# A change to a kernel

A Trainium2 kernel in raw Bass. Each change is traced through the code before it is run; then its result is given, and at the end why.

## The inputs

From the reference program:

~~~python
D_MODEL = 1024
BATCH = 1
SEQ = 512
DEPTH = 2
HEAD_DIM = 64
SWA_HEADS = 8
SWA_KV_HEADS = 2
SWA_WINDOW = 128
SWA_BLOCK = SWA_WINDOW
RWKV_HEADS = 8
RWKV_DIM = RWKV_HEADS * HEAD_DIM
RWKV_W_LORA = 64
RWKV_A_LORA = 64
RWKV_G_LORA = 128
RWKV_GN_EPS = 64e-5
NSA_HEADS = 16
NSA_KV_HEADS = 4
CMP_LEN = 32
CMP_STRIDE = 16
CMP_HIDDEN = 256
SEL_LEN = 64
N_SEL = 8
NSA_WINDOW = 256
NSA_QBLOCK = 64
N_BRANCH = 3
D_FF = 2816
CONV_WIDTH = 3
NORM_EPS = 1e-6
N_EVEN = (DEPTH + 1) // 2
N_ODD = DEPTH // 2
SWA_Q_COLS = SWA_HEADS * HEAD_DIM
SWA_KV_COLS = SWA_KV_HEADS * HEAD_DIM
SWA_COLS = SWA_Q_COLS + 2 * SWA_KV_COLS
RWKV_SPLITS = (RWKV_DIM, RWKV_DIM, RWKV_DIM, RWKV_W_LORA, RWKV_A_LORA, RWKV_G_LORA)
RWKV_COLS = sum(RWKV_SPLITS)
HY_COLS = SWA_COLS + RWKV_COLS
HY_OUT = SWA_Q_COLS + RWKV_DIM
NSA_KV_COLS = NSA_KV_HEADS * HEAD_DIM
NSA_SPLITS = (NSA_HEADS * HEAD_DIM,) + (NSA_KV_COLS,) * 6 + (NSA_HEADS * N_BRANCH,)
NSA_COLS = sum(NSA_SPLITS)
DEPTH_2 = 1
def setup_inputs(seed=0):
    out = dict(first_inputs(seed))
    for name, value in second_inputs(seed + 1).items():
        if name != "x":
            out[name + "_2"] = value
    return out
def setup_inputs(seed=0):
    import zlib
    import numpy as np
    out = dict(_drawn_inputs(seed))
    spreads = {}
    factors = {'swa_sinks': 3.041,
     'rwkv_ln_b': 4.396,
     'nsa_cmp_pos_k': 8.0,
     'ffn_conv_b': 6.283,
     'ffn1_norm_pre_2': 3.357,
     'ffn1_norm_post_2': 4.923,
     'mix_norm_post_2': 2.749,
     'rel_bias_table_2': 3.701,
     'lru_b_x_2': 8.0,
     'lru_b_a_2': 23.339,
     'ffn2_norm_pre_2': 4.065,
     'ffn2_norm_post_2': 6.075}
    for name, (base, spread) in spreads.items():
        noise = np.random.default_rng([zlib.crc32(name.encode()), seed]).standard_normal(out[name].shape)
        drawn = base * np.exp(spread * noise) if base else spread * noise
        out[name] = __import__('jax').numpy.asarray(drawn.astype(out[name].dtype))
    for name, factor in factors.items():
        out[name] = (out[name] * factor).astype(out[name].dtype)
    return out
~~~

## The kernel

This version passes the check below. Parts that the changes do not touch are left out, as marked.

~~~python
from contextlib import ExitStack
import numpy as np
import concourse.bass as bass
from concourse import mybir
F32 = mybir.dt.float32
F32R = mybir.dt.float32r
ALU = mybir.AluOpType
ACT = mybir.ActivationFunctionType
AX = mybir.AxisListType
P = 128
T = 512
D = 1024
KD = D // P
D_FF = 2816
KF = D_FF // P
EPS = 1e-6
UB = 8
SLOTS = 6
# ... lines 19 to 24 stand in the diff
    def __init__(self, k, name, parts, banks=None):
        self.banks, self.bank_wait = [], []
        for t in range(len(parts)):
            bank = banks[t % len(banks)] if banks else (k.tiles + t) % BANKS
            self.banks.append(bank)
            self.bank_wait.append(k.last_tile.get(bank, 0))
            k.last_tile[bank] = k.tiles + t + 1
        self.w = k.w[name]
        self.parts = parts
        self.tiles = len(parts)
        self.u0, self.n0 = k.units, k.tiles
        self.at, self.tile_mm = [], []
        self.ends = set()
        b = 0
        blocks = sum(kt for kt, _, _ in parts)
        for kt, _, _ in parts:
# ... lines 41 to 53 left out
    def unit(self, t, kk):
        return self.u0 + (self.at[t] + kk) // UB
# ... lines 56 to 61 left out
class Kit:
# ... lines 63 to 68 left out
        self.phases = []
# ... lines 70 to 72 left out
    def span(self, name, n):
        base = self.counts.get(name, 0)
        self.counts[name] = base + n
        return base
    def v(self, name, t=0, n=1):
        c = self.cols[name]
        return self.vec[:, c + t:c + t + n]
    def bank(self, g, t):
        return self.psum[:, g.banks[t]]
# ... lines 82 to 93 left out
    def dve_prepare(self, dve, upto):
        while self.dve_unit < min(upto, self.units):
            u = self.dve_unit
            dve.wait_ge(self.hi_done, u + 1)
            dve.tensor_tensor(self.w_lo[u % SLOTS][:], self.raw[u % SLOTS][:], self.w_hi[u % SLOTS][:].bitcast(F32),
                              ALU.subtract).then_inc(self.lo_done, 1)
            self.dve_unit += 1
    def act_ahead(self, act, g, t):
        self.act_prepare(act, g.last_unit(t) + 1 + AHEAD)
    def dve_ahead(self, dve, g, t):
        self.dve_prepare(dve, g.last_unit(t) + 1 + AHEAD)
    def weights(self, g, t, kk):
        u, c = g.unit(t, kk), (g.at[t] + kk) % UB * P
        return self.w_hi[u % SLOTS][:, c:c + P], self.w_lo[u % SLOTS][:, c:c + P]
    def wait_bank(self, pe, g, t):
        if g.bank_wait[t]:
            pe.wait_ge(self.bank_free, g.bank_wait[t])
    def pe_block(self, pe, g, t, kk):
        kt, x_hi, x_lo = g.parts[t]
        bank, (hi, lo) = self.bank(g, t), self.weights(g, t, kk)
        if kk == 0:
            self.wait_bank(pe, g, t)
        if kk == 0 or (g.at[t] + kk) % UB == 0:
            pe.wait_ge(self.lo_done, g.unit(t, kk) + 1)
        pe.matmul(bank[:], hi, x_hi[:, kk], start=kk == 0, stop=False)
        pe.matmul(bank[:], hi, x_lo[:, kk], start=False, stop=False)
        mm = pe.matmul(bank[:], lo, x_hi[:, kk], start=False, stop=kk == kt - 1)
        if g.at[t] + kk in g.ends:
            mm.then_inc(self.mm, 1)
    def pe_tile(self, pe, g, t, wait_k=None):
        for kk in range(g.parts[t][0]):
# ... lines 125 to 154 stand in the diff
        for _ in range(n):
            pe.matmul(bank[:, 0:P], self.ones[:], self.ones[:], start=True, stop=True)
    def tile_ready(self, eng, g, t):
        eng.wait_ge(self.mm, g.tile_mm[t])
    def tile_kept(self, eng, g, t):
        eng.wait_ge(self.bank_free, g.n0 + t + 1)
def no_part(*_):
    pass
class Phase:
    def __init__(self, act=no_part, pool=no_part, pe=no_part, dve=no_part):
        self.act, self.pool, self.pe, self.dve = act, pool, pe, dve
class Boundary:
    def __init__(self, k, gain, sem, first=None):
        self.k, self.gain, self.first = k, gain, first
# ... lines 169 to 201 stand in the diff
        dve.wait_ge(self.squared, self.event * KD + t + 1)
        if t == 1:
            dve.tensor_tensor(k.acc[:], k.sq[0][:], k.sq[1][:], ALU.add).then_inc(k.x_summed, 1)
# ... lines 205 to 299 stand in the diff
        sem(f"up_{n}") for n in ("first", "tap1", "tap2", "opened", "scaled", "high", "low"))
    n0 = k.span("up", KF)
    v0 = k.span("up_conv", KF) if conv else 0
    c, h_hi, h_lo, pre = mem.c, mem.h_hi, mem.h_lo, k.sq
    def act(act):
        for p in range(KF):
            k.act_ahead(act, g, 2 * p)
            k.tile_kept(act, g, 2 * p)
            if conv:
                act.activation(c[p % 2][:], pre[p % 2][:], ACT.Identity, bias=k.v(conv + "_b", p),
                               scale=k.v(conv + "_w2", p)).then_inc(first, 1)
            else:
                act.activation(c[p % 2][:], pre[p % 2][:], ACT.Silu).then_inc(opened, 1)
            k.act_ahead(act, g, 2 * p + 1)
# ... lines 314 to 318 left out
    def dve(dve):
        norm.rn_ready(dve)
        for p in range(KF):
            gate, val = k.bank(g, 2 * p), k.bank(g, 2 * p + 1)
            k.dve_ahead(dve, g, 2 * p)
            k.tile_ready(dve, g, 2 * p)
            dve.tensor_tensor(pre[p % 2][:], gate[:], k.rn[:], ALU.mult).then_inc(k.bank_free, 1)
            if conv:
                dve.wait_ge(first, v0 + p + 1)
                dve.scalar_tensor_tensor(out=c[p % 2][:, 1:T], in0=pre[p % 2][:, 0:T - 1], scalar=k.v(conv + "_w1", p),
                                         in1=c[p % 2][:, 1:T], op0=ALU.mult, op1=ALU.add).then_inc(tap1, 1)
                dve.wait_ge(tap1, v0 + p + 1)
                dve.scalar_tensor_tensor(out=c[p % 2][:, 2:T], in0=pre[p % 2][:, 0:T - 2], scalar=k.v(conv + "_w0", p),
                                         in1=c[p % 2][:, 2:T], op0=ALU.mult, op1=ALU.add).then_inc(tap2, 1)
            k.dve_ahead(dve, g, 2 * p + 1)
            dve.wait_ge(opened, n0 + p + 1)
            dve.tensor_tensor(c[p % 2][:], c[p % 2][:], k.rn[:], ALU.mult).then_inc(scaled, 1)
            k.tile_ready(dve, g, 2 * p + 1)
            dve.wait_ge(scaled, n0 + p + 1)
# ... lines 338 to 344 stand in the diff
    g = Product(k, down, plain(KD, KF, mem.h_hi, mem.h_lo))
    return residual(k, g, mem.m, gain_post, gain_next, sem, h_ready), g
HD = 64
CH = 64
TT = T // P
DECAY = float(np.exp(-0.5))
# ... lines 351 to 353 left out
def hybrid_input(k, name, z, keep_scale, mu, mem, sem, norm, const_ready):
    g = Product(k, name, plain(20, KD, k.x_hi, k.x_lo))
    kept, mixed, low, lora, sig, sqk, ssk, normc, lnn, inv, cum, prev, exps, own, rk, bs, bon, b2 = (
        sem(f"rw_{n}") for n in ("kept", "mixed", "low", "lora", "sig", "sqk", "ssk", "normc", "lnn", "inv",
                                 "cum", "prev", "exps", "own", "rk", "bs", "bon", "b2"))
    zr, zk, zv = (z[:, 6 + 4 * j:10 + 4 * j] for j in range(3))
    square = (k.acc, k.r)
    one, two = k.psum[:, 6], k.psum[:, 7]
    def act(act):
        for i in range(20):
# ... lines 364 to 382 left out
            if 10 <= i < 14:
                t = i - 10
                act.wait_ge(normc, t + 1)
                act.activation(mem.a[:, t], mem.a[:, t], ACT.Ln).then_inc(lnn, 1)
                act.wait_ge(lnn, t + 1)
                act.activation(mem.a[:, t], mem.a[:, t], ACT.Exp, scale=-0.5).then_inc(inv, 1)
            if 10 <= i < 14:
                t = i - 10
                act.wait_ge(cum, t + 1)
                act.activation(mem.e1[:, t], mem.l[:, t], ACT.Exp, scale=-DECAY).then_inc(exps, 1)
                act.wait_ge(prev, t + 1)
                act.activation(mem.ld[:, t], mem.ld[:, t], ACT.Exp, scale=-DECAY).then_inc(exps, 1)
                act.wait_ge(exps, 3 * t + 1)
                act.activation(mem.l[:, t], mem.l[:, t], ACT.Exp, scale=DECAY).then_inc(exps, 1)
            if HY_ORDER[i] >= 6:
# ... lines 398 to 404 stand in the diff
                c = slice(t * P, (t + 1) * P)
                if t == 0:
                    pe.wait_ge(mem.loaded, 32)
                    pe.wait_ge(low, 1)
                else:
                    pe.wait_ge(sig, 2 * t)
# ... lines 411 to 517 left out
        self.at = {s: n for n, s in enumerate(self.steps)}
# ... lines 519 to 525 left out
def rwkv_core(k, z, mem, before, sem):
# ... lines 527 to 529 left out
    low, high = slice(0, HD), slice(HD, P)
# ... lines 531 to 540 left out
    def pe(pe):
# ... lines 542 to 549 left out
        def square(db, lhs, rhs):
            for hh in range(8):
                for c in range(2):
                    mm = pe.matmul(db[halves[c], 0, hh * HD:(hh + 1) * HD], block(lhs, c, hh), block(rhs, c, hh), start=True, stop=True)
            mm.then_inc(made, 1)
# ... lines 555 to 765 left out
class RecurrentOut:
    STEPS = (("mean", 0), ("mean", 1), ("var", 0), ("mean", 2), ("var", 1), ("mean", 3), ("var", 2), ("gate", 0), ("var", 3),
             ("gate", 1), ("gate", 2), ("gate", 3))
    def __init__(self, k, mem, before, bonus_done, sem):
        self.k, self.mem, self.before, self.bonus_done = k, mem, before, bonus_done
        self.mean, self.centred, self.squared, self.var, self.root, self.own, self.gated, self.opened, self.high, self.low = (
            sem(f"gn_{n}") for n in ("mean", "centred", "squared", "var", "root", "own", "gated", "opened", "high", "low"))
        self.bank = k.psum[:, 7]
# ... lines 774 to 861 left out
        self.group, self.scores, self.items, self.blocks, self.last = group, scores, items, blocks, last
# ... lines 863 to 865 left out
def paired_attention(k, mem, groups, parts, before, sem, head, guest=None):
    score, low, prob, turned, copied, mixed, taken, own, back, high, lowered = (
        sem(f"pa_{n}") for n in ("score", "low", "prob", "turned", "copied", "mixed", "taken", "own", "back", "high", "lowered"))
    score_bank = ((k.psum[:, 0], k.psum[:, 1]), (k.psum[:, 2], k.psum[:, 3]))
    turn_bank, out_bank = (k.psum[:, 4], k.psum[:, 5]), (k.psum[:, 6],) if guest else (k.psum[:, 6], k.psum[:, 7])
    N, G = len(parts), len(groups)
# ... lines 872 to 874 left out
    ends = {part.group: p for p, part in enumerate(parts) if part.last}
# ... lines 876 to 880 left out
        for n, (_, _, _, place) in enumerate(part.blocks):
# ... lines 882 to 891 left out
    s0, l0, p0 = k.span("pa_score", N), k.span("pa_low", sum(len(x.items) for x in parts)), k.span("pa_prob", sum(len(x.items) for x in parts) + (2 * G if sinks else 0))
    t0, c0 = k.span("pa_turned", sum(len(c) for c in chunks)), k.span("pa_copied", sum(len(c) for c in chunks))
# ... lines 894 to 975 left out
    def act(act):
# ... lines 977 to 979 left out
        def exps(p):
# ... lines 981 to 990 left out
            if sinks:
                for half in range(2):
                    i = base - l0 + half
                    act.activation(mem.es[:, i:i + 1], groups[parts[p].group].sinks[half], ACT.Exp, scale=-1.0,
                                   bias=mem.mn[:, i:i + 1]).then_inc(prob, 1)
# ... lines 996 to 1076 left out
    k.phases.append(Phase(pe=pe, act=act, dve=dve))
def turn_values(k, pieces, before, sem, spread=None):
    turned, kept = sem("values_turned"), sem("values_kept")
    n0 = k.values_turned
# ... lines 1081 to 1083 left out
        for n, (sources, _) in enumerate(pieces):
# ... lines 1085 to 1113 left out
    k.phases.append(Phase(dve=sinks, pool=clear))
    groups, parts = [], []
# ... lines 1116 to 1136 left out
NG, NH = 4, 16
NC = (T - 32) // 16 + 1
# ... lines 1139 to 1141 left out
SEGS, SEG = NG * T // 16, T // 16
def nsa_input(k, z, mem, dram, sem, norm):
    g = Product(k, "nsa_in", plain(21, KD, k.x_hi, k.x_lo))
    hidden, opened, made, kept, gates_turned, gates_open, valid, cleared = (
# ... lines 1146 to 1151 left out
    def act(act):
        for i in range(21):
# ... lines 1154 to 1163 left out
            if i in (7, 13):
# ... lines 1165 to 1171 left out
                for ft in range(2):
                    act.activation(mem.hid[:, s, ft], seg[:, ft], ACT.Gelu_apprx_tanh,
                                   bias=mem.hb[:, s, ft:ft + 1]).then_inc(opened, 1)
            if i == 9:
                act.wait_ge(made, 1)
                for at in (0, NC + T):
                    act.activation(mem.keys[:, :, at:at + NC], two[:, 0:64].rearrange("p (a n) -> p a n", a=2)[:, :, 0:NC],
                                   ACT.Copy).then_inc(kept, 1)
            if i in (10, 12):
                for t in (i - 10, i - 9):
                    act.wait_ge(made, 2 + t)
                    act.activation(mem.vt[t][:].rearrange("p (s v) -> p s v", v=HD + 1)[:, :, 0:HD],
                                   turns[t].rearrange("p (s v) -> p s v", v=HD), ACT.Copy).then_inc(kept, 1)
            if i == 14:
                act.wait_ge(gates_turned, 1)
                act.activation(mem.gates[:], two.rearrange("p (t n) -> p t n", t=TT)[:, :, 0:3 * NH], ACT.Sigmoid).then_inc(gates_open, 1)
            if i == 16:
                act.wait_ge(made, 6)
                act.wait_ge(cleared, 3)
                for half in range(2):
                    r = slice(half * 32, half * 32 + NC)
# ... lines 1193 to 1199 stand in the diff
                if s == 0:
                    pe.wait_ge(loaded_k, 16 * 5)
                    pe.wait_ge(cleared, 5)
                else:
                    pe.wait_ge(loaded_v, 16)
                    pe.wait_ge(kept, 6)
# ... lines 1206 to 1242 left out
    def dve(dve):
        norm.rn_ready(dve)
        for i in range(21):
            k.dve_ahead(dve, g, i)
            if i == 15:
                dve.wait_ge(gates_open, 1)
                g0 = mem.gates[:, 0].rearrange("p (h b) -> p h b", b=3)[:, :, 0]
                dve.tensor_scalar(g0, g0, k.first_block[:, 0:1], None, ALU.mult).then_inc(valid, 1)
            k.tile_ready(dve, g, i)
            f = NSA_ORDER[i]
            out, product, factor = mem.keys[:, f - ZKW, NC:NC + T] if f in (ZKW, ZKW + 1) else z[:, f], k.bank(g, i)[:], k.rn[:]
            if ZKC <= f < ZKC + 4:
                out = out.rearrange("p (b n) -> p n b", b=16)
                product, factor = (x.rearrange("p (n b) -> p n b", b=16) for x in (product, factor))
            dve.scalar_tensor_tensor(out=out, in0=product, scalar=k.v("scale1", f), in1=factor,
                                     op0=ALU.mult, op1=ALU.mult).then_inc(k.bank_free, 1)
    def pool(pool):
# ... lines 1260 to 1262 left out
        for half in range(2):
# ... lines 1264 to 1273 left out
        for s in range(2):
            pool.wait_ge(moved[s], 64)
            last = mem.wide[s][:].rearrange("p (c b n) -> p c b n", c=NG, b=16)[:, NG - 1, :, SEG - 1]
# ... lines 1277 to 1282 left out
    k.phases.append(Phase(act=act, pe=pe, dve=dve, pool=pool))
# ... lines 1284 to 1296 left out
def nsa(k, z, mem, ready, sem, head):
    V, least = HD + 1, 3.0e38
    groups, parts = [], []
    for pair in range(2):
        for j in range(4):
            for t in range(TT):
                w0 = max(t - 2, 0)
                nw, ns = (t - w0 + 1) * P, (t + 1) * P
                first, at_comp, at_local = (0, 0, NC) if t < TT - 1 else (NC + w0 * P, nw, 0)
# ... lines 1306 to 1334 left out
def lru_input(k, name, mem, sem, norm):
    g = Product(k, name, plain(KD, KD, k.x_hi, k.x_lo), range(BANKS))
    first, tap1, tap2, tap3, sp = (sem(f"lru_{n}") for n in ("first", "tap1", "tap2", "tap3", "sp"))
    c = mem.lru_small
    def act(act):
# ... lines 1340 to 1344 left out
        for t in range(KD):
            k.act_ahead(act, g, t)
            k.tile_kept(act, g, t)
            act.activation(mem.xc[:, t], k.sq[t % 2][:], ACT.Identity, bias=k.v("lconv_b", t),
                           scale=k.v("lconv_w3", t)).then_inc(first, 1)
    def dve(dve):
        norm.rn_ready(dve)
        for t in range(KD):
            k.dve_ahead(dve, g, t)
            k.tile_ready(dve, g, t)
            dve.tensor_tensor(k.sq[t % 2][:], k.bank(g, t)[:], k.rn[:], ALU.mult).then_inc(k.bank_free, 1)
            for d, (before, after) in enumerate(((first, tap1), (tap1, tap2), (tap2, tap3)), 1):
                dve.wait_ge(before, t + 1)
                dve.scalar_tensor_tensor(out=mem.xc[:, t, d:T], in0=k.sq[t % 2][:, 0:T - d], scalar=k.v(f"lconv_w{3 - d}", t),
                                         in1=mem.xc[:, t, d:T], op0=ALU.mult, op1=ALU.add).then_inc(after, 1)
        dve.wait_ge(sp, 3)
        dve.tensor_scalar(c[:, 1], k.v("a_param", 0, KD), -1.0, 0.0, ALU.mult, ALU.max).then_inc(sp, 1)
        dve.wait_ge(sp, 4)
        dve.tensor_tensor(c[:, 1], c[:, 1], c[:, 0], ALU.add).then_inc(sp, 1)
# ... lines 1364 to 1370 stand in the diff
        self.k, self.mem, self.source, self.dram = k, mem, source, dram
        self.tap3, self.sp = sem("lru_tap3"), sem("lru_sp")
        self.pair, self.gx, self.ga, self.ex, self.th, self.own, self.q, self.root, self.b, self.h = (
            sem(f"lru_{n}") for n in ("pair", "gx", "ga", "ex", "th", "own", "q", "root", "b", "h"))
        self.picked, self.made, self.written = sem("rel_picked"), sem("rel_made"), sem("rel_written")
        self.ones = sem("dl_ones")
# ... lines 1377 to 1411 left out
    def act(self, act, h):
# ... lines 1413 to 1423 left out
        if h in (9, 16):
# ... lines 1425 to 1427 left out
            first = 0 if h == 9 else 4
# ... lines 1429 to 1433 left out
    def dve(self, dve, h):
        if h == 1:
            mem, half = self.mem, SKEW // 2
            dve.wait_ge(self.picked, 1)
            for j, bank in enumerate((3, 7)):
                dve.tensor_tensor(mem.rv[:, j * half:(j + 1) * half], mem.rmask[:, j * half:(j + 1) * half],
                                  self.k.psum[0:12, bank, 0:half], ALU.subtract).then_inc(self.made, 1)
        if 11 <= h < 15:
            self.squares(dve, h - 11)
# ... lines 1443 to 1481 left out
class Dilated:
    VALUES = {0: 0, 1: 1, 2: 2}
    SCORES = {0: 0, 3: 1, 5: 2, 7: 3}
    TURNS = {3: (0, 0), 5: (1, 0), 6: (1, 1), 8: (2, 0), 9: (2, 1), 10: (3, 0), 11: (3, 1), 12: (3, 2)}
# ... lines 1486 to 1507 left out
    def pe(self, pe, h):
        k, mem, s, z = self.k, self.mem, self.s, self.z
        if h - 1 in self.TURNS:
            t, c = self.TURNS[h - 1]
            n, blocks, first, last = self.chunks[(t, c)]
# ... lines 1513 to 1539 left out
        if h in self.TURNS:
            t, c = self.TURNS[h]
            n, blocks, _, _ = self.chunks[(t, c)]
# ... lines 1543 to 1630 left out
        for half in range(2):
# ... lines 1632 to 1643 left out
    def dve(dve):
        for i in range(g.tiles):
            k.dve_ahead(dve, g, i)
            pieces.dve(dve, 2 * i)
            pieces.dve(dve, 2 * i + 1)
            if s == 1:
                scan.tail_dve(dve, i)
            k.tile_ready(dve, g, i)
            dve.scalar_tensor_tensor(out=mem.z[s % 2][:, i], in0=k.bank(g, i)[:], scalar=k.v("scale2", i), in1=k.rn[:],
                                     op0=ALU.mult, op1=ALU.mult).then_inc(k.bank_free, 1)
    k.phases.append(Phase(act=act, pe=lambda pe: hosted_pe(k, pe, g, pieces), dve=dve, pool=scan.pool if s == 0 else no_part))
# ... lines 1655 to 1657 left out
    opened, product, high, low = (sem(f"rec_{n}") for n in ("opened", "product", "high", "low"))
# ... lines 1659 to 1667 left out
    def dve(dve):
        scan.done(dve)
        for t in range(KD):
            k.dve_ahead(dve, g, t)
            pieces.dve(dve, 2 * t)
            pieces.dve(dve, 2 * t + 1)
            k.tile_ready(dve, g, t)
            dve.tensor_tensor(mem.c[t % 2][:], k.bank(g, t)[:], k.rn[:], ALU.mult).then_inc(k.bank_free, 1)
            dve.wait_ge(opened, t + 1)
            dve.tensor_tensor(k.ht[t % 2][:], mem.c[t % 2][:], mem.h[:, t], ALU.mult).then_inc(product, 1)
            dve.wait_ge(high, t + 1)
            dve.tensor_tensor(mem.rec_lo[:, t], k.ht[t % 2][:], mem.rec_hi[:, t].bitcast(F32), ALU.subtract).then_inc(low, 1)
    k.phases.append(Phase(act=act, pe=lambda pe: hosted_pe(k, pe, g, pieces), dve=dve))
    return lambda eng: eng.wait_ge(low, KD)
def blend(k, mem, attended, recurred, sem):
    at, rec, h = (4, mem.at_hi, mem.at_lo), (KD, mem.rec_hi, mem.rec_lo), (KD, k.x_hi, k.x_lo)
    g = Product(k, "blend", [at, h, rec, h] * KD)
    opened, summed, high, low = (sem(f"bl_{n}") for n in ("opened", "summed", "high", "low"))
# ... lines 1686 to 1701 left out
    def dve(dve):
        for f in range(KD):
            for b in range(2):
                gate = 4 * f + 2 * b + 1
                k.dve_ahead(dve, g, gate)
                k.tile_ready(dve, g, gate)
                dve.tensor_tensor(mem.c[b][:], k.bank(g, gate)[:], k.rn[:], ALU.mult).then_inc(gated, 1)
                dve.wait_ge(opened, 2 * f + b + 1)
                dve.tensor_tensor(k.ht[b][:], mem.c[b][:], k.bank(g, gate - 1)[:], ALU.mult).then_inc(k.bank_free, 2)
            k.tile_kept(dve, g, 4 * f + 3)
            if f:
                dve.wait_ge(low, f)
            dve.tensor_tensor(k.r[:], k.ht[0][:], k.ht[1][:], ALU.add).then_inc(summed, 1)
            dve.wait_ge(high, f + 1)
            dve.tensor_tensor(mem.m_lo[:, f], k.r[:], mem.m_hi[:, f].bitcast(F32), ALU.subtract).then_inc(low, 1)
    k.phases.append(Phase(act=act, pe=pe, dve=dve))
# ... lines 1718 to 1757 left out
def build(nc, dram, cols, ccols, out):
    names = {}
    with ExitStack() as ctx:
        def sem(name):
            if name not in names:
                names[name] = ctx.enter_context(nc.semaphore(name))
            return names[name]
        def sb(name, shape, dt=F32, stack=ctx):
            return stack.enter_context(nc.sbuf_tensor(name, shape, dt))
# ... lines 1767 to 1780 left out
        k.sq = [sb(f"sq{j}", [P, T]) for j in range(2)]
        k.ht = [sb(f"ht{j}", [P, T]) for j in range(2)]
        k.acc, k.ln, k.r, k.rn = (sb(n, [P, T]) for n in ("acc", "ln", "r", "rn"))
        k.ones, k.mean, k.gn_eps, k.keep_scale = sb("ones", [P, P]), sb("mean", [P, P]), sb("gn_eps", [P, 1]), sb("keep_scale", [P, 20])
        k.eps = sb("eps", [P, 1])
# ... lines 1786 to 1790 left out
        k.stat_bank, k.warm_bank = psum[:, 6], psum[:, 7]
        k.raw_in = [sem(f"raw_in{j}") for j in range(SLOTS)]
        k.hi_done, k.lo_done, k.mm, k.bank_free = sem("hi_done"), sem("lo_done"), sem("mm"), sem("bank_free")
        k.x_updated, k.x_hi_done, k.x_lo_done, k.x_summed, k.x_stat = (
            sem(n) for n in ("x_updated", "x_hi_done", "x_lo_done", "x_summed", "x_stat"))
        loaded, loaded_const, set_up, stored = sem("loaded"), sem("loaded_const"), sem("set_up"), sem("stored")
# ... lines 1797 to 1799 left out
        N = Memory()
# ... lines 1801 to 1805 left out
        k.x_hi = sb("x_hi", [P, KD, T], F32R)
        k.x_lo = sb("x_lo", [P, KD, T], F32R)
# ... lines 1808 to 1835 left out
        with ExitStack() as s:
# ... lines 1837 to 1849 left out
            with ExitStack() as s2:
                last = [sb(f"dil_last{j}", [P, T], stack=s2) for j in range(7)]
# ... lines 1852 to 1885 left out
        def wait_x(eng, t):
            if t == 0:
                eng.wait_ge(loaded, 16)
            eng.wait_ge(x_in[t // 2], 32)
        norm = first_norm(k, "mix_pre0", sem, wait_x)
# ... lines 1891 to 1898 left out
        k.phases.append(Phase(act=load_late))
# ... lines 1900 to 1905 left out
        k.phases.append(Phase(pool=clear))
# ... lines 1907 to 1916 left out
        head = EarlyHead(k, g, (4, 5, 6, 7, 0, 1, 2, 3), hybrid_ready)
        swa(k, z0, S, core.done, sem, head, rout)
        norm = residual(k, g, mix_m, "mix_post0", "ffn_pre0", sem, head=head)
        norm, ffn0 = feed_forward(k, "up0", "down0", ffn, norm, "ffn_post0", "mix_pre1", sem, "conv0")
        nsa_in, load_nsa, nsa_ready = nsa_input(k, z1, N, dram, sem, norm)
        g = Product(k, "nsa_out", plain(KD, KD, k.x_hi, k.x_lo), range(BANKS))
        head = EarlyHead(k, g, range(KD), lambda pe, kk: pe.wait_ge(heads_done, 4 + kk + 1))
        nsa(k, z1, N, nsa_ready, sem, head)
        norm = residual(k, g, mix_m, "mix_post1", "ffn_pre1", sem, head=head)
        norm, _ = feed_forward(k, "up1", "down1", ffn, norm, "ffn_post1", "f1_pre", sem, "conv1")
        norm, ffn_end = feed_forward(k, "f1up", "f1down", ffn, norm, "f1_post", "mix_pre2", sem)
# ... lines 1928 to 1935 left out
        k.phases.append(Phase(act=load_lru))
# ... lines 1937 to 1945 left out
        norm = residual(k, g, ffn.m, "mix_post2", "f2_pre", sem, merged_done)
        last, _ = feed_forward(k, "f2up", "f2down", ffn, norm, "f2_post", None, sem)
        block = ctx.enter_context(nc.Block())
        @block.sync
        def _(sp):
            sp.dma_start(vec[:], dram["in_vec"]).then_inc(loaded, 16)
            k.sp_units(sp, 0, SLOTS)
            sp.dma_start(const[:], dram["in_const"]).then_inc(loaded_const, 16)
            sp.dma_start(L0.wa2[:], dram["in_wa2"]).then_inc(L0.loaded, 16)
            sp.dma_start(L0.keep[:], dram["c_keep"]).then_inc(L0.loaded, 16)
            k.sp_units(sp, SLOTS, nsa_in.u0 + SLOTS)
# ... lines 1957 to 1966 stand in the diff
                act.dma_start(k.x[:, t], dram["in_x"][:, t]).then_inc(x_in[t // 2], 16)
# ... lines 1968 to 1977 stand in the diff
                ph.pool(pool)
        @block.tensor
        def _(pe):
            pe.wait_ge(set_up, 4)
            for ph in k.phases:
                ph.pe(pe)
        @block.vector
        def _(dve):
            dve.memset(k.ones[:], 1.0).then_inc(set_up, 1)
            dve.memset(k.mean[:], 1.0 / D).then_inc(set_up, 1)
            dve.memset(k.eps[:], EPS).then_inc(set_up, 1)
# ... lines 1989 to 1999 left out
def kernel(**inputs):
# ... lines 2001 to 2003 left out
    def blocks(w):
        K, N = w.shape
# ... lines 2006 to 2008 left out
    def tiles(w):
        return in_units(blocks(w).reshape(-1, P, P))
    def interleave(u, v):
        K, N = u.shape
# ... lines 2013 to 2053 left out
    half = np.arange(P)[:, None] // HD
# ... lines 2055 to 2070 left out
        c, at = {}, 0
# ... lines 2072 to 2098 left out
~~~

## The check

Each version is built for the chip and then run in the instruction-level simulator with its race detector on. The run must end, and the outputs must be finite and agree with the reference within bounds. A version can fail by a data race, a semaphore race, a deadlock, NaN or inf, wrong values, a read of memory that it has not written, or a refusal by the build. The simulator fills memory that was never written with NaN and refuses most reads of bytes that still belong to an earlier tile.

## Change 1, to the kernel above

~~~diff
--- before.py
+++ after.py
@@ -19,6 +19,8 @@
 AHEAD = 4
 BANKS = 6
 HEADS_OUT = 4
+HALVED = 2
+ALL, TOKENS = slice(0, T), (slice(0, T // 2), slice(T // 2, T))
 LN_EXP = "natural_log_exp_and_others"
 BIG = 1.0e30
 class Product:
@@ -125,30 +127,54 @@
             if wait_k:
                 wait_k(pe, kk)
             self.pe_block(pe, g, t, kk)
-    def pe_head(self, pe, g, event):
+    def pe_half_block(self, pe, g, t, kk, bank, half):
+        kt, x_hi, x_lo = g.parts[t]
+        (hi, lo), c = self.weights(g, t, kk), TOKENS[half]
+        if half == 0:
+            if kk == 0:
+                self.wait_bank(pe, g, t)
+            if kk == 0 or (g.at[t] + kk) % UB == 0:
+                pe.wait_ge(self.lo_done, g.unit(t, kk) + 1)
+        pe.matmul(bank[:, c], hi, x_hi[:, kk, c], start=kk == 0, stop=False)
+        pe.matmul(bank[:, c], hi, x_lo[:, kk, c], start=False, stop=False)
+        mm = pe.matmul(bank[:, c], lo, x_hi[:, kk, c], start=False, stop=kk == kt - 1)
+        if half == 1 and g.at[t] + kk in g.ends:
+            mm.then_inc(self.mm, 1)
+        return mm
+    def pe_head(self, pe, g, norm):
         kt, x_hi, x_lo = g.parts[0]
-        for kk in range(kt + 1):
-            if kk < kt:
-                pe.wait_ge(self.x_hi_done, event * KD + kk + 1)
-                for t in range(HEADS_OUT):
-                    hi, lo = self.weights(g, t, kk)
-                    if kk == 0:
-                        self.wait_bank(pe, g, t)
-                        pe.wait_ge(self.lo_done, g.unit(t, 0) + 1)
-                    pe.matmul(self.bank(g, t)[:], hi, x_hi[:, kk], start=kk == 0, stop=False)
-                    pe.matmul(self.bank(g, t)[:], lo, x_hi[:, kk], start=False, stop=False)
-            if kk == kt:
-                pe.wait_ge(self.x_summed, (event + 1) * (KD - 1))
-                pe.matmul(self.stat_bank[:], self.mean[:], self.acc[:], start=True, stop=True).then_inc(self.x_stat, 1)
-            if kk >= 1:
-                pe.wait_ge(self.x_lo_done, event * KD + kk)
-                for t in range(HEADS_OUT):
-                    hi, _ = self.weights(g, t, kk - 1)
-                    mm = pe.matmul(self.bank(g, t)[:], hi, x_lo[:, kk - 1], start=False, stop=kk == kt)
-                    if kk == kt:
-                        mm.then_inc(self.mm, 1)
-    def pe_normed(self, pe, g, event):
-        self.pe_head(pe, g, event)
+        last = len(norm.pieces) - 1
+        def high(n):
+            kk, c = norm.pieces[n]
+            pe.wait_ge(self.x_hi_done, norm.hi0 + n + 1)
+            for t in range(HEADS_OUT):
+                hi, lo = self.weights(g, t, kk)
+                if n == 0:
+                    self.wait_bank(pe, g, t)
+                    pe.wait_ge(self.lo_done, g.unit(t, 0) + 1)
+                    if t == HEADS_OUT // 2:
+                        norm.last_stat(pe)
+                pe.matmul(self.bank(g, t)[:, c], hi, x_hi[:, kk, c], start=n == 0, stop=False)
+                pe.matmul(self.bank(g, t)[:, c], lo, x_hi[:, kk, c], start=False, stop=False)
+        def low(n):
+            kk, c = norm.pieces[n]
+            pe.wait_ge(self.x_lo_done, norm.lo0 + n + 1)
+            for t in range(HEADS_OUT):
+                hi, _ = self.weights(g, t, kk)
+                mm = pe.matmul(self.bank(g, t)[:, c], hi, x_lo[:, kk, c], start=False, stop=n == last)
+                if n == last:
+                    mm.then_inc(self.mm, 1)
+        for n in range(last + 1):
+            if norm.halved and n == norm.halved:
+                low(n - 1)
+            high(n)
+            if n >= 1 and n != norm.halved:
+                low(n - 1)
+        pe.wait_ge(self.x_summed, (norm.event + 1) * (KD - 1))
+        pe.matmul(self.stat_bank[:], self.mean[:], self.acc[:], start=True, stop=True).then_inc(self.x_stat, 1)
+        low(last)
+    def pe_normed(self, pe, g, norm):
+        self.pe_head(pe, g, norm)
         for t in range(HEADS_OUT, g.tiles):
             self.pe_tile(pe, g, t)
     def warm(self, pe, bank, n):
@@ -169,33 +195,51 @@
         self.event = k.span("boundaries", 1)
         self.term, self.squared, self.root = sem("x_term"), sem("x_squared"), sem("x_root")
         self.next_unit = k.units
-        self.held = k.ht if gain else k.ht + k.sq
-        self.updates = 0 if first else k.span("x_updates", KD)
-        self.terms = 0 if first else k.span("x_terms", KD)
-    def wait_x(self, eng, t):
+        self.halved = 0 if first else HALVED if gain else KD
+        self.pieces = [(t, half) for half in TOKENS for t in range(self.halved)] + [(t, ALL) for t in range(self.halved, KD)]
+        self.held = k.ht if gain else k.ht + k.sq[:1]
+        n = len(self.pieces)
+        self.hi0, self.lo0 = k.span("x_hi", n if gain else 0), k.span("x_lo", n if gain else 0)
+        self.updates = 0 if first else k.span("x_updates", n)
+        self.terms = 0 if first else k.span("x_terms", n)
+    def wait_x(self, eng, n):
         if self.first:
-            self.first(eng, t)
+            self.first(eng, n)
         else:
-            eng.wait_ge(self.k.x_updated, self.updates + t + 1)
+            eng.wait_ge(self.k.x_updated, self.updates + n + 1)
+    def high(self, act, n):
+        k, (t, c) = self.k, self.pieces[n]
+        self.wait_x(act, n)
+        act.activation(k.x_hi[:, t, c], k.x[:, t, c], ACT.Copy, scale=k.v(self.gain, t)).then_inc(k.x_hi_done, 1)
+    def square(self, act, t):
+        k = self.k
+        if t >= 2:
+            act.wait_ge(k.x_summed, self.event * (KD - 1) + max(1, t - 2))
+        act.activation(k.sq[t % 2][:], k.x[:, t], ACT.Square).then_inc(self.squared, 1)
     def act(self, act):
-        k, n0 = self.k, self.event * KD
+        k, late = self.k, self.halved
+        for n in range(late, 2 * late):
+            self.high(act, n)
         for t in range(KD):
-            self.wait_x(act, t)
-            act.activation(k.x_hi[:, t], k.x[:, t], ACT.Copy, scale=k.v(self.gain, t)).then_inc(k.x_hi_done, 1)
+            if t >= late:
+                self.high(act, t + late)
             if t == 0 and self.first:
                 k.act_prepare(act, HEADS_OUT)
-            if t >= 2:
-                act.wait_ge(k.x_summed, self.event * (KD - 1) + max(1, t - 2))
-            act.activation(k.sq[t % 2][:], k.x[:, t], ACT.Square).then_inc(self.squared, 1)
+            if not late:
+                self.square(act, t)
+            elif t >= 1:
+                self.square(act, t - 1)
+        if late:
+            self.square(act, KD - 1)
         k.act_prepare(act, self.next_unit + SLOTS)
         act.wait_ge(k.x_stat, self.event + 1)
         act.activation(k.ln[:], k.stat_bank[:], ACT.Ln, bias=k.eps[:, 0:1]).then_inc(self.root, 1)
         act.wait_ge(self.root, 2 * self.event + 1)
         act.activation(k.rn[:], k.ln[:], ACT.Exp, scale=-0.5).then_inc(self.root, 1)
-    def low(self, dve, t):
-        k = self.k
-        dve.wait_ge(k.x_hi_done, self.event * KD + t + 1)
-        dve.scalar_tensor_tensor(out=k.x_lo[:, t], in0=k.x[:, t], scalar=k.v(self.gain, t), in1=k.x_hi[:, t].bitcast(F32),
+    def low(self, dve, n):
+        k, (t, c) = self.k, self.pieces[n]
+        dve.wait_ge(k.x_hi_done, self.hi0 + n + 1)
+        dve.scalar_tensor_tensor(out=k.x_lo[:, t, c], in0=k.x[:, t, c], scalar=k.v(self.gain, t), in1=k.x_hi[:, t, c].bitcast(F32),
                                  op0=ALU.mult, op1=ALU.subtract).then_inc(k.x_lo_done, 1)
     def add_square(self, dve, t):
         k, s0 = self.k, self.event * (KD - 1)
@@ -205,95 +249,156 @@
         elif t > 1:
             dve.wait_ge(k.x_summed, s0 + t - 1)
             dve.tensor_tensor(k.acc[:], k.acc[:], k.sq[t % 2][:], ALU.add).then_inc(k.x_summed, 1)
-    def update(self, dve, m, t):
-        k = self.k
-        if t >= 4:
-            dve.wait_ge(k.x_updated, self.updates + t - 3)
-        dve.tensor_tensor(self.held[t % len(self.held)][:], m[:, t], k.r[:], ALU.mult).then_inc(self.term, 1)
-    def add(self, dve, t):
-        k = self.k
-        dve.wait_ge(self.term, self.terms + t + 1)
-        dve.tensor_tensor(k.x[:, t], k.x[:, t], self.held[t % len(self.held)][:], ALU.add).then_inc(k.x_updated, 1)
-    def dve(self, dve, m=None):
-        if m is not None:
-            self.update(dve, m, 0)
+    def update(self, dve, m, n):
+        k, (t, c), deep = self.k, self.pieces[n], len(self.held)
+        if n >= deep:
+            dve.wait_ge(k.x_updated, self.updates + n - deep + 1)
+        dve.tensor_tensor(self.held[n % deep][:, c], m[:, t, c], k.r[:, c], ALU.mult).then_inc(self.term, 1)
+    def add(self, dve, n):
+        k, (t, c) = self.k, self.pieces[n]
+        dve.wait_ge(self.term, self.terms + n + 1)
+        dve.tensor_tensor(k.x[:, t, c], k.x[:, t, c], self.held[n % len(self.held)][:, c], ALU.add).then_inc(k.x_updated, 1)
+    def dve(self, dve):
         for t in range(KD):
-            if m is None:
-                self.first(dve, t)
-            else:
-                self.add(dve, t)
-                if t + 1 < KD:
-                    self.update(dve, m, t + 1)
+            self.first(dve, t)
             if t >= 1:
                 self.low(dve, t - 1)
                 self.add_square(dve, t - 1)
-            if t == 0 and self.first:
+            if t == 0:
                 self.k.dve_prepare(dve, HEADS_OUT)
         self.low(dve, KD - 1)
         self.add_square(dve, KD - 1)
         self.k.dve_prepare(dve, self.next_unit + SLOTS)
+    def dve_halved(self, dve, m, second_half, roots):
+        late, n = self.halved, len(self.pieces)
+        roots(dve, 0)
+        for j in range(late):
+            self.update(dve, m, j)
+            self.add(dve, j)
+        for j in range(late - 1):
+            self.low(dve, j)
+        second_half(dve)
+        self.low(dve, late - 1)
+        roots(dve, 1)
+        self.update(dve, m, late)
+        for j in range(late, n):
+            self.add(dve, j)
+            if j + 1 < n:
+                self.update(dve, m, j + 1)
+            if j > late:
+                self.low(dve, j - 1)
+            if j - late > late:
+                self.add_square(dve, j - late - 1)
+        self.low(dve, n - 1)
+        self.add_square(dve, KD - 2)
+        self.add_square(dve, KD - 1)
+        self.k.dve_prepare(dve, self.next_unit + SLOTS)
+    def dve_last(self, dve, m, second_half, roots):
+        roots(dve, 0)
+        for n in range(2 * KD):
+            if n == 1:
+                second_half(dve)
+            if n == KD:
+                roots(dve, 1)
+            self.update(dve, m, n)
+            self.add(dve, n)
     def rn_ready(self, eng):
         eng.wait_ge(self.root, 2 * self.event + 2)
 def first_norm(k, gain, sem, wait_x):
     b = Boundary(k, gain, sem, wait_x)
+    b.last_stat = no_part
     k.phases.append(Phase(act=b.act, dve=b.dve))
     return b
 def residual(k, g, m, gain_post, gain_pre, sem, wait_input=None, head=None):
-    squared, summed, stat, root, kept = (sem(f"post_{n}") for n in ("squared", "summed", "stat", "root", "kept"))
+    squared, summed, stat, root, half_done = (sem(f"post_{n}") for n in ("squared", "summed", "stat", "root", "half_done"))
     e = k.span("post_events", 1)
-    n0, s0 = e * KD, e * (KD - 2)
-    b = Boundary(k, gain_pre, sem) if gain_pre else None
-    last = Boundary(k, None, sem) if not gain_pre else None
+    n0, s0, c0, r0 = e * (KD + 1), e * (KD - 2), 2 * e, 4 * e
+    b = Boundary(k, gain_pre, sem)
+    t, kt = KD - 1, g.parts[KD - 1][0]
+    banks = (k.bank(g, t), k.warm_bank)
     def act(act):
-        for t in range(KD):
-            k.act_ahead(act, g, t)
-            if t == KD - 1:
-                act.preload_act_table_set(LN_EXP)
-            k.tile_ready(act, g, t)
-            if t >= 2:
-                act.wait_ge(summed, s0 + max(1, t - 2))
-            act.activation(k.sq[t % 2][:], k.bank(g, t)[:], ACT.Square).then_inc(squared, 1)
-        act.wait_ge(stat, e + 1)
-        act.activation(k.ln[:], k.stat_bank[:], ACT.Ln, bias=k.eps[:, 0:1]).then_inc(root, 1)
-        act.wait_ge(root, 2 * e + 1)
-        act.activation(k.r[:], k.ln[:], ACT.Exp, scale=-0.5).then_inc(root, 1)
-        if b:
+        for i in range(KD - 1):
+            k.act_ahead(act, g, i)
+            k.tile_ready(act, g, i)
+            if i >= 2:
+                act.wait_ge(summed, s0 + max(1, i - 2))
+            act.activation(k.sq[i % 2][:], k.bank(g, i)[:], ACT.Square).then_inc(squared, 1)
+        k.act_ahead(act, g, t)
+        act.preload_act_table_set(LN_EXP)
+        def half_root(half):
+            c = TOKENS[half]
+            act.wait_ge(stat, c0 + half + 1)
+            act.activation(k.ln[:, c], k.stat_bank[:, c], ACT.Ln, bias=k.eps[:, 0:1]).then_inc(root, 1)
+            act.wait_ge(root, r0 + 2 * half + 1)
+            act.activation(k.r[:, c], k.ln[:, c], ACT.Exp, scale=-0.5).then_inc(root, 1)
+        act.wait_ge(summed, s0 + t - 2)
+        act.wait_ge(half_done, e + 1)
+        act.activation(k.sq[t % 2][:, TOKENS[0]], banks[0][:, TOKENS[0]], ACT.Square).then_inc(squared, 1)
+        half_root(0)
+        if gain_pre:
+            b.high(act, 0)
+        k.tile_ready(act, g, t)
+        act.activation(k.sq[t % 2][:, TOKENS[1]], banks[1][:, TOKENS[1]], ACT.Square).then_inc(squared, 1)
+        if gain_pre:
+            for n in range(1, HALVED):
+                b.high(act, n)
+        half_root(1)
+        if gain_pre:
             b.act(act)
+    def first_stat(pe):
+        pe.wait_ge(squared, n0 + KD)
+        pe.matmul(k.stat_bank[:, TOKENS[0]], k.mean[:], k.sq[t % 2][:, TOKENS[0]], start=False, stop=True).then_inc(stat, 1)
+    def last_stat(pe):
+        pe.wait_ge(squared, n0 + KD + 1)
+        pe.matmul(k.stat_bank[:, TOKENS[1]], k.mean[:], k.sq[t % 2][:, TOKENS[1]], start=False, stop=True).then_inc(stat, 1)
     def pe(pe):
-        for t in range(HEADS_OUT if head else 0, KD - 1):
-            k.pe_tile(pe, g, t, wait_input if t == 0 else None)
-        t, kt = KD - 1, g.parts[KD - 1][0]
-        for kk in range(kt - 1):
-            k.pe_block(pe, g, t, kk)
-        pe.wait_ge(summed, s0 + KD - 2)
-        pe.matmul(k.stat_bank[:], k.mean[:], k.acc[:], start=True, stop=False)
-        k.pe_block(pe, g, t, kt - 1)
-        k.warm(pe, k.warm_bank, 3)
-        pe.wait_ge(squared, n0 + KD)
-        pe.matmul(k.stat_bank[:], k.mean[:], k.sq[t % 2][:], start=False, stop=True).then_inc(stat, 1)
-        k.warm(pe, k.warm_bank, 16)
+        for i in range(HEADS_OUT if head else 0, KD - 1):
+            k.pe_tile(pe, g, i, wait_input if i == 0 else None)
+        at = g.at[t]
+        firsts = [0] + [kk for kk in range(1, kt) if (at + kk) % UB == 0]
+        for first, end in zip(firsts, firsts[1:] + [kt]):
+            for half in range(2):
+                for kk in range(first, end):
+                    if kk == kt - 1 and half == 0:
+                        pe.wait_ge(summed, s0 + KD - 2)
+                        pe.matmul(k.stat_bank[:, TOKENS[0]], k.mean[:], k.acc[:, TOKENS[0]], start=True, stop=False)
+                    if kk == kt - 5 and half == 1:
+                        first_stat(pe)
+                    if kk == kt - 1 and half == 1:
+                        pe.wait_ge(root, r0 + 1)
+                        pe.matmul(k.stat_bank[:, TOKENS[1]], k.mean[:], k.acc[:, TOKENS[1]], start=True, stop=False)
+                    mm = k.pe_half_block(pe, g, t, kk, banks[half], half)
+                    if half == 0 and kk == kt - 1:
+                        mm.then_inc(half_done, 1)
+        if not gain_pre:
+            last_stat(pe)
     def dve(dve):
-        for t in range(KD):
-            k.dve_ahead(dve, g, t)
-            dve.wait_ge(squared, n0 + t + 1)
-            if t == 1:
+        for i in range(KD - 1):
+            k.dve_ahead(dve, g, i)
+            dve.wait_ge(squared, n0 + i + 1)
+            if i == 1:
                 dve.tensor_tensor(k.acc[:], k.sq[0][:], k.sq[1][:], ALU.add).then_inc(summed, 1)
-            elif 1 < t < KD - 1:
-                dve.wait_ge(summed, s0 + t - 1)
-                dve.tensor_tensor(k.acc[:], k.acc[:], k.sq[t % 2][:], ALU.add).then_inc(summed, 1)
-            dve.tensor_scalar(m[:, t], k.bank(g, t)[:], k.v(gain_post, t), None, ALU.mult).then_inc(k.bank_free, 1)
-        dve.wait_ge(k.bank_free, g.n0 + g.tiles)
-        dve.wait_ge(root, 2 * e + 2)
-        if b:
-            b.dve(dve, m)
+            elif i > 1:
+                dve.wait_ge(summed, s0 + i - 1)
+                dve.tensor_tensor(k.acc[:], k.acc[:], k.sq[i % 2][:], ALU.add).then_inc(summed, 1)
+            dve.tensor_scalar(m[:, i], k.bank(g, i)[:], k.v(gain_post, i), None, ALU.mult).then_inc(k.bank_free, 1)
+        k.dve_ahead(dve, g, t)
+        dve.wait_ge(squared, n0 + KD)
+        dve.tensor_scalar(m[:, t, TOKENS[0]], banks[0][:, TOKENS[0]], k.v(gain_post, t), None, ALU.mult)
+        dve.wait_ge(k.bank_free, g.n0 + t)
+        def second_half(dve):
+            dve.wait_ge(squared, n0 + KD + 1)
+            dve.tensor_scalar(m[:, t, TOKENS[1]], banks[1][:, TOKENS[1]], k.v(gain_post, t), None, ALU.mult).then_inc(k.bank_free, 1)
+            dve.wait_ge(k.bank_free, g.n0 + g.tiles)
+        def roots(dve, half):
+            dve.wait_ge(root, r0 + 2 * half + 2)
+        if gain_pre:
+            b.dve_halved(dve, m, second_half, roots)
         else:
-            last.update(dve, m, 0)
-            for t in range(KD):
-                if t + 1 < KD:
-                    last.update(dve, m, t + 1)
-                last.add(dve, t)
+            b.dve_last(dve, m, second_half, roots)
+    b.last_stat = last_stat
     k.phases.append(Phase(act=act, pe=pe, dve=dve))
-    return b or last
+    return b
 def ffn_up(k, name, mem, sem, norm, conv=None):
     g = Product(k, name, plain(2 * KF, KD, k.x_hi, k.x_lo))
     first, tap1, tap2, opened, scaled, high, low = (
@@ -338,7 +443,7 @@
             dve.tensor_tensor(k.ht[p % 2][:], c[p % 2][:], val[:], ALU.mult).then_inc(k.bank_free, 1)
             dve.wait_ge(high, n0 + p + 1)
             dve.tensor_tensor(h_lo[:, p], k.ht[p % 2][:], h_hi[:, p].bitcast(F32), ALU.subtract).then_inc(low, 1)
-    k.phases.append(Phase(act=act, pe=lambda pe: k.pe_normed(pe, g, norm.event), dve=dve))
+    k.phases.append(Phase(act=act, pe=lambda pe: k.pe_normed(pe, g, norm), dve=dve))
     return lambda pe, t: pe.wait_ge(low, n0 + t + 1)
 def feed_forward(k, up, down, mem, norm, gain_post, gain_next, sem, conv=None):
     h_ready = ffn_up(k, up, mem, sem, norm, conv)
@@ -398,7 +503,7 @@
                 k.tile_kept(act, g, i)
                 act.activation(z[:, HY_ORDER[i]], k.sq[i % 2][:], ACT.Identity, scale=keep_scale(HY_ORDER[i])).then_inc(kept, 1)
     def pe(pe):
-        k.pe_head(pe, g, norm.event)
+        k.pe_head(pe, g, norm)
         for i in range(HEADS_OUT, 20):
             if 5 <= i < 9:
                 t = i - 5
@@ -1193,7 +1298,7 @@
                     act.activation(mem.vc[r].rearrange("p (a h v) -> p a h v", a=2, h=2)[:, :, half, 0:HD],
                                    two[r, 0:2 * HD].rearrange("p (a v) -> p a v", a=2), ACT.Copy).then_inc(kept, 1)
     def pe(pe):
-        k.pe_head(pe, g, norm.event)
+        k.pe_head(pe, g, norm)
         for i in range(HEADS_OUT, 21):
             if i in (7, 13):
                 s = (i - 7) // 6
@@ -1364,7 +1469,7 @@
         dve.wait_ge(sp, 5)
         dve.tensor_scalar(c[:, 2], c[:, 1], -8.0, None, ALU.mult).then_inc(sp, 1)
         dve.tensor_scalar(c[:, 3], c[:, 1], -4.0, None, ALU.mult).then_inc(sp, 1)
-    k.phases.append(Phase(act=act, pe=lambda pe: k.pe_normed(pe, g, norm.event), dve=dve))
+    k.phases.append(Phase(act=act, pe=lambda pe: k.pe_normed(pe, g, norm), dve=dve))
     return g
 class Scan:
     def __init__(self, k, mem, source, dram, sem):
@@ -1957,10 +2062,11 @@
             ffn0.finished(sp, k)
             load_nsa(sp)
             k.sp_units(sp, nsa_in.u0 + SLOTS, k.units)
-            for t in range(0, KD, 2):
-                last.wait_x(sp, t)
-                sp.dma_start(out[:, t], k.x[:, t]).then_inc(stored, 16)
-            sp.wait_ge(stored, 16 * KD)
+            for n in range(0, 2 * KD, 2):
+                t, c = last.pieces[n]
+                last.wait_x(sp, n)
+                sp.dma_start(out[:, t, c], k.x[:, t, c]).then_inc(stored, 16)
+            sp.wait_ge(stored, 32 * KD)
         @block.scalar
         def _(act):
             for t in range(KD):
@@ -1968,10 +2074,11 @@
             act.wait_ge(set_up, 4)
             for ph in k.phases:
                 ph.act(act)
-            for t in range(1, KD, 2):
-                last.wait_x(act, t)
-                act.dma_start(out[:, t], k.x[:, t]).then_inc(stored, 16)
-            act.wait_ge(stored, 16 * KD)
+            for n in range(1, 2 * KD, 2):
+                t, c = last.pieces[n]
+                last.wait_x(act, n)
+                act.dma_start(out[:, t, c], k.x[:, t, c]).then_inc(stored, 16)
+            act.wait_ge(stored, 32 * KD)
         @block.gpsimd
         def _(pool):
             for ph in k.phases:
~~~

### Trace

1. Hunks in order.
   - Constants `HALVED = 2`, `TOKENS` and `ALL` split the 512 tokens at 256.
   - `pe_half_block` is new. `pe_head` is rewritten over `norm.pieces`; it touches x_hi_done, x_lo_done, x_summed, x_stat, mm and the product banks.
   - `Boundary` changes its spans (`x_hi`, `x_lo`, `x_updates`, `x_terms`), `held`, `high`, `square`, `act`, `low`, `update`, `add`, and gains `dve_halved` and `dve_last`.
   - `residual` splits tile 7 into token halves in `k.bank(g, 7)` and bank 7 (`warm_bank`), with statistics in bank 6 and a new semaphore `post_half_done`.
   - Callers pass `norm` in place of `norm.event`.
   - The final stores go by piece, 16 pieces, with `stored` at 512.

2. Pieces. With a gain and no `first`, `halved` is 2, so the pieces are 0:(0,T0), 1:(1,T0), 2:(0,T1), 3:(1,T1), 4:(2,ALL) up to 9:(7,ALL), ten in all. The last boundary has 16 half pieces. The first has 8 full ones with `halved` 0, where `hi0`, `lo0` and the loops reduce to the old form.

3. Does `pe_head` keep the written bits right? Piece 0 runs `start=n == 0`, which clears the bits of the whole 2 KiB bank and writes columns 0:256. Piece 2 writes columns 256:512 with start=False. The Trainium skill (PSUM) states that a matmul without the clear flag overwrites where the bit is clear, so the high matmul overwrites and the next one adds. The order of lows is low(0), low(1), high(2), high(3), low(2), and so on to low(9), each piece once. Correct.

4. Tile 7 in `residual`. For kt=8, at=56: one segment 0..8. Half 0 runs all kk into `k.bank(g, 7)`, half 1 into bank 7. For kt=22 and at=154 (if the left-out lines pack blocks without gaps) the segments are 0..6, 6..14, 14..22. `kt - 5` is 3 or 17, in the last segment, so `first_stat` comes after half 0's accumulator matmul and before half 1's. Bank 6 columns 256:512 start with a clear only after `pe.wait_ge(root, r0 + 1)`, when ACT's Ln has read the first half and that group has stopped. No bank collision there.

5. Could the half statistics lock up? ACT waits `half_done`, raised by half 0's last matmul, then squares (squared n0+8). PE's `first_stat` waits n0+8 and raises stat c0+1; Ln raises root r0+1; PE finishes half 1 and mm rises. ACT's `b.high(act, 0)` needs x_updated from DVE's piece 0, which needs root r0+2, already issued by ACT. PE's `last_stat` waits n0+9, and ACT's second square needs only `tile_ready`. This part advances.

6. `dve_halved` up to the second half: update/add pieces 0 and 1; low(0); `second_half` waits squared n0+9; low(1) waits x_hi_done hi0+2, given by ACT's high(1); roots(1) waits root r0+4, given after `last_stat`, which runs in high(0) at t=2. The bank waits there need at most tile 7's bank_free, raised by `second_half`. So DVE reaches update(2).

7. The main loop of `dve_halved`, with late=2 and n=10, checked for which squares it sums:
   - j=2, 3: add, update, and at j=3 low(2). `j - late > late` is 0>2, then 1>2: no sum.
   - j=4: 2>2 is false: no sum.
   - j=5: 3>2, `self.add_square(dve, j - late - 1)` is add_square(2).
   - j=6: 3. j=7: 4. j=8: 5. j=9: 6.
   - After the loop: low(9), add_square(6), add_square(7).
   So the sequence is 2, 3, 4, 5, 6, 6, 7. Index 1 never appears and 6 appears twice.

8. Does anything make up for index 1? `add_square` forms the initial sum only under `if t == 1`: `k.acc = sq[0] + sq[1]`, raising x_summed. For t>1 it waits `dve.wait_ge(k.x_summed, s0 + t - 1)` with s0 = event*7. The first boundary, through `Boundary.dve`, calls t = 0..7 and leaves x_summed at 7. The first residual's boundary has event 1, so s0=7. add_square(2) needs squared ≥ 8+3 = 11 and then x_summed ≥ 8. Among the printed lines only `add_square` raises x_summed.

9. ACT's side of the same boundary. `b.act` does high(2), high(3), then at t=1 square(0), t=2 high(4) and square(1), t=3 high(5) and square(2). square(2) has `act.wait_ge(k.x_summed, self.event * (KD - 1) + max(1, t - 2))`, which is x_summed ≥ 8. That value would come from add_square(1). squared stands at 8+2 = 10.

10. The two meet. DVE reaches j=5, having done add(5), update(6) and low(4) (ACT issued high(4)), and waits for squared ≥ 11. ACT waits for x_summed ≥ 8 before it can give 11. Even if squared reached 11, DVE would then wait for the same x_summed ≥ 8. PE is in `pe_head`: high(5) and low(4) can run, then high(6) waits for x_hi_done hi0+7, which ACT has not issued. No engine can raise x_summed. SP and Pool do not touch it in any printed line.

11. Is there a schedule that avoids this? The semaphore values are fixed by program order on each engine and the missing increment is missing on every schedule. The first such boundary is the residual after `swa` ("mix_post0" to "ffn_pre0"), so it is met in the first layer.

12. Remaining places. `dve_last` does update and add in one stream, with held depth 3 (`ht` and sq[0]); n ≥ 3 waits x_updated n-2, which the preceding adds give. sq[0]'s former reader, DVE's i=6 sum, precedes root through summed and stat. The stores: 8 on each queue, 16 × 16 = 256 in total, but both queues wait `stored` for `32 * KD`, which is 256. Step 1 named 512; the right value is 256, and it agrees. The uncounted DVE op on `m[:, 7, T0]` is followed by a counted DVE op on the same FIFO engine and a wait on it before `m[:, 7]` is read whole.

13. Weighing: the split statistics and the PSUM halves hold up. The index `j - late - 1` leaves out add_square(1), whose increment both ACT's square(2) and DVE's add_square(2) require. The forecast is a stop at the first halved boundary: a deadlock certain on every schedule, before any output is written.

Verdict before the run: it deadlocks (chance of passing: 3 in 100).

### Result

The version deadlocked.

~~~text
DeadlockException: Deadlock detected!
simulate(): machine quiescent with 55 timeline(s) still parked — deadlock:
  core 0 I-119: parked on SemWait { wait: SyncWait { sync_type: semaphore, id: 108, ant_name: Some("mm"), wait_mode: sem_ge_imm, wait_value: Some(29), wait_reg: None }, receive_overhead_ns: 0 }
  core 0 I-1493: parked on SemWait { wait: SyncWait { sync_type: semaphore, id: 113, ant_name: Some("x_summed"), wait_mode: sem_ge_imm, wait_value: Some(8), wait_reg: None }, receive_overhead_ns: 8 }
  core 0 I-20839: parked on SemWait { wait: SyncWait { sync_type: semaphore, id: 124, ant_name: Some("x_squared"), wait_mode: sem_ge_imm, wait_value: Some(11), wait_reg: None }, receive_overhead_ns: 11 }
[cut]
~~~

## Trying a fix

Steps 7 to 10 found it: I-1493 waits for `x_summed` 8, I-20839 for `x_squared` 11, both needing omitted `add_square(1)`. The repair must supply 1 to 5 inside `dve_halved`'s loop; `j - late - 2` does this and removes the duplicate 6. The message is cut.

~~~diff
--- before.py
+++ after.py
@@ -289,5 +289,5 @@
                 self.low(dve, j - 1)
             if j - late > late:
-                self.add_square(dve, j - late - 1)
+                self.add_square(dve, j - late - 2)
         self.low(dve, n - 1)
         self.add_square(dve, KD - 2)
~~~

Pieces 5 to 9 now sum squares 1 to 5, and the tail adds 6 and 7, giving seven `x_summed` increments. ACT can issue `square(1)` after `high(4)`, and each later square waits only for a sum already reachable. Each `low` also meets a prior `high`. The remaining risk is a fault that the first stop hid, in the half-tile banks, the final stores or left-out lines that count the old events; the printed waits close, so a pass is likely. Chance of passing: 88 in 100.

The patched version passed the check.

The run confirms that the printed waits close and the outputs agree in the simulator; the patched version was not run on a chip. The patch cures the fault: squares 1 to 7 are each handled once, with square 0 folded into the first sum. It adds no wait, and gives up neither the token halves nor an overlap. The run does not test the left-out lines' old counts one by one.

## Why change 1 failed

The rule comes from the code: a wait needs an increment that is issued without depending on that wait. `add_square` raises `x_summed` without first waiting on it only in its `t == 1` branch, and every later sum and `square` from 2 on builds on that.

Before the change one loop in `Boundary.dve` called `add_square` for t - 1 at each t ≥ 1 and for `KD - 1` after it, so the sum for 1 came before every later sum and nothing was repeated; the call for 0 only waited. The circular waits are in the program itself, so a chip would hang too (not run).

The trace in hindsight. Step 7 decided it by listing the calls; steps 8 to 10 turned the missing 1 into the two waits that the message prints.

One false step: step 1 says "`stored` at 512"; 32 × 8 is 256, which step 12 itself corrects.

Step 4's packing of the 22-block product rested on left-out lines, as it said. The wait of I-119 for `mm` ≥ 29 fits the first tile after 20 + 8 tiles, so it is likely a consequence of the stop at event 1. The doubts closed in steps 3 to 6 and 12 concern lines that the patched version keeps, so its pass supports them in the simulator; it settles nothing about the chip.

To carry over. When a reduction is moved into a re-indexed loop with some calls left after it, list every index the calls receive and check that each index whose call forms a sum appears once, above all the one whose branch raises the semaphore without waiting on it. A call that only waits, as the one for 0 does here, may go if a later wait covers it.
